# A change to a kernel

A Trainium2 kernel in Tile. Each change is traced through the code before it is run; then its result is given, and at the end why.

## The inputs

From the reference program:

~~~python
D_MODEL = 1024
BATCH = 1
SEQ = 512
DEPTH = 1
CHUNK = 64
EPS = 1e-6
D_A = D_MODEL
CONV_A = 3
D_B = D_MODEL
LRU_HEADS = 16
LRU_BW = D_B // LRU_HEADS
CONV_B = 4
LRU_C = 8.0
D_C = D_MODEL
RWKV_HEAD = 64
RWKV_HEADS = D_C // RWKV_HEAD
R_W = 64
R_A = 64
R_V = 32
R_G = 128
LNX_EPS = RWKV_HEAD * 1e-5
D_FF = 4 * D_MODEL
N_BRANCH = 3
COLS_A = 3 * D_A
COLS_B = 2 * D_B
COLS_GATE = N_BRANCH * D_MODEL
COLS_C = 3 * D_C + R_W + R_A + R_G
N_IN = COLS_A + COLS_B + COLS_GATE + COLS_C
DEPTH_2 = 2
GRID_W = 64
Q_BLOCK = 128
ROPE_THETA = 10000.0
MLA_HEADS = 8
MLA_Q_LORA = 512
MLA_KV_LORA = 256
MLA_NOPE = 64
MLA_ROPE = 32
MLA_V = 64
GQA_Q_HEADS = 8
GQA_KV_HEADS = 2
GQA_HEAD_DIM = 64
DIFF_HEADS = 8
DIFF_QK = 64
DIFF_V = 2 * DIFF_QK
REL_BUCKETS = 32
REL_MAX_DIST = 128
MOE_GROUPS = 4
MOE_EXPERTS_PER_GROUP = 8
MOE_EXPERTS = MOE_GROUPS * MOE_EXPERTS_PER_GROUP
MOE_TOP_K = 2
MOE_HIDDEN = 512
MOE_BLOCK = 128
AB_IN = sum(AB_SPLITS)
C_OUT = DIFF_HEADS * DIFF_V
def setup_inputs(seed=0):
    out = dict(first_inputs(seed))
    for name, value in second_inputs(seed + 1).items():
        if name != "x":
            out[name + "_2"] = value
    return out
def setup_inputs(seed=0):
    import zlib
    import numpy as np
    out = dict(_drawn_inputs(seed))
    spreads = {}
    factors = {'merge_b': 8.0,
     'lru_conv_b': 5.93,
     'lru_ba': 8.0,
     'lru_bi': 8.0,
     'rwkv_w2': 8.0,
     'rwkv_a0': 3.889,
     'rwkv_a2': 3.914,
     'rwkv_kk': 3.74,
     'rwkv_ka': 3.554,
     'rwkv_lnx_g': 3.142,
     'rwkv_lnx_b': 8.0,
     'norm_mix_2': 8.0,
     'norm_ffn_2': 4.076,
     'ab_q_a_norm_2': 8.0,
     'ab_w_qb_2': 3.135,
     'ab_kv_a_norm_2': 8.0,
     'ab_mla_qn_2': 8.0,
     'ab_mla_kn_2': 8.0,
     'ab_gqa_qn_2': 8.0,
     'ab_gqa_kn_2': 8.0,
     'c_qn_2': 8.0,
     'c_kn_2': 8.0,
     'c_lam_q1_2': 6.641,
     'c_lam_k1_2': 3.791,
     'c_lam_q2_2': 5.016,
     'c_lam_k2_2': 200.0,
     'c_subln_2': 8.0,
     'moe_b_group_2': 5.707,
     'moe_b_expert_2': 7.805}
    for name, (base, spread) in spreads.items():
        noise = np.random.default_rng([zlib.crc32(name.encode()), seed]).standard_normal(out[name].shape)
        drawn = base * np.exp(spread * noise) if base else spread * noise
        out[name] = __import__('jax').numpy.asarray(drawn.astype(out[name].dtype))
    for name, factor in factors.items():
        out[name] = (out[name] * factor).astype(out[name].dtype)
    return out
~~~

## The kernel

This version passes the check below. Parts that the changes do not touch are left out, as marked.

~~~python
import math
from contextlib import ExitStack
import numpy as np
import concourse.bass as bass
import concourse.tile as tile
from concourse import mybir
F32 = mybir.dt.float32
F32R = mybir.dt.float32r
I32 = mybir.dt.int32
AF = mybir.ActivationFunctionType
ALU = mybir.AluOpType
AX = mybir.AxisListType
PSUM = bass.MemoryType.PSUM
DRAM = bass.MemoryType.DRAM
P = 128
T = 512
D = 1024
NJ = D // P
# ... lines 19 to 37 left out
def lay_out_first(i):
# ... lines 39 to 45 left out
    for t in range(4):
        vec[f"cb{t}"] = g("lru_conv_w")[0, t]
# ... lines 48 to 87 left out
class Ctx:
    pass
def split3(nc, hi, lo, full, eng_lo=None):
    nc.scalar.activation(hi, full, AF.Copy)
    (eng_lo or nc.vector).tensor_tensor(lo, full, hi.bitcast(F32), op=ALU.subtract)
# ... lines 93 to 111 left out
def weights(nc, K):
    while len(K.got) < 2 and K.plan:
        src, gate = K.plan.pop(0)
# ... lines 115 to 123 left out
        split3(nc, wh, wl, raw)
        K.got.append((wh, wl))
    return K.got.pop(0)
# ... lines 127 to 133 left out
def channels(nc, K, ps, xn, gain, shift=None, tmp=None):
    for k in range(NJ):
        pt = to_channels(nc, K, ps, xn, k)
        if shift is None:
            nc.scalar.activation(K.hh[:, k], pt, AF.Copy, scale=gain(k))
            nc.vector.scalar_tensor_tensor(K.hl[:, k], pt, gain(k), K.hh[:, k].bitcast(F32), op0=ALU.mult, op1=ALU.subtract)
        else:
# ... lines 141 to 143 left out
            nc.gpsimd.tensor_scalar(K.hl[:, k], t, 1.0, shift(k), op0=ALU.mult, op1=ALU.add)
        yield
def need(K, k):
    while K.chunks is not None and K.n_chunks <= k + AHEAD:
        if next(K.chunks, 0) == 0:
# ... lines 149 to 152 left out
def first_block(tc, K, d, stage=9, dbg=None):
# ... lines 154 to 168 left out
    hh, hl = K.hh, K.hl
# ... lines 170 to 178 left out
    V = lambda n, j: pv[:, VI[n] * NJ + j: VI[n] * NJ + j + 1]
# ... lines 180 to 242 left out
    def dense(idx, name):
        assert order.pop(0) == idx
# ... lines 245 to 247 left out
        for k in range(NJ):
            need(K, k)
            mm3(nc, o, wh[:, k], wl[:, k], hh[:, k], hl[:, k], k == 0, k == NJ - 1)
# ... lines 251 to 254 left out
    def step():
        for e in list(sides):
            e[1] -= 1
            if e[1] <= 0:
                n = next(e[0], -1)
# ... lines 260 to 275 left out
    for out, h, g in ((xz, slice(0, 64), slice(64, P)), (xa, slice(64, P), slice(0, 64))):
# ... lines 277 to 284 left out
    split3(nc, xgh, xgl, xg)
# ... lines 286 to 293 left out
    def wpart(src, name):
# ... lines 295 to 298 left out
        split3(nc, h, lo, t)
        return h, lo
    def low_rank(o, src, name, x, h):
        wh, wl = wpart(src, name)
        nc.tensor.matmul(o, wh, x, start=True, stop=False)
        nc.tensor.matmul(o, wl[h], x[h], start=False, stop=True, tile_position=(h.start, 0))
# ... lines 305 to 319 left out
    def rkv(j, st):
# ... lines 321 to 328 left out
        low_rank(z, d["w2"][:, j * P:(j + 1) * P], "w2", xz, slice(0, 64))
# ... lines 330 to 332 left out
        low_rank(az, d["a2"][:, j * P:(j + 1) * P], "a2", xa, slice(64, P))
# ... lines 334 to 362 left out
        def rest():
# ... lines 364 to 375 left out
            yield 4
# ... lines 377 to 382 left out
            for hb in range(2):
                if hb:
                    yield
                pm = psx.tile([P, 8, 2 * L], F32, tag="x", name="pm")
                for c8 in range(8):
                    if c8 == 4:
                        yield
                    c = hb * 8 + c8
                    for h in range(2):
                        q = slice(64 * h, 64 * h + 64)
                        nc.tensor.matmul(pm[q, c8], bk[q, c].rearrange("p a l -> p (a l)"),
                                         ar[q, :, c], start=True, stop=True,
                                         tile_position=(64 * h, 64 * h))
                nc.vector.tensor_tensor(MT[:, hb * 8:hb * 8 + 8], pm, mask.unsqueeze(1).to_broadcast([P, 8, 2 * L]), op=ALU.mult)
            for h in range(2):
                q = slice(64 * h, 64 * h + L)
                nc.sync.dma_start(st["ad"][jj, h].rearrange("c s t -> s c t"), MT[q, :, 0:L])
            yield
            for hb in range(2):
                if hb:
                    yield
                pb = psx.tile([P, 8, 64], F32, tag="x", name="pb")
                for c8 in range(8):
                    if c8 == 4:
                        yield
                    c = hb * 8 + c8
                    for h in range(2):
                        q = slice(64 * h, 64 * h + 64)
                        nc.tensor.matmul(pb[q, c8], bk[q, c].rearrange("p a l -> p (a l)"), ident[q, q], start=True, stop=True,
                                         tile_position=(64 * h, 64 * h))
                nc.scalar.activation(BK[:, hb * 8:hb * 8 + 8], pb, AF.Copy)
            yield
            for hb in range(2):
                if hb:
                    yield
                pb = psx.tile([P, 8, 64], F32, tag="x", name="pvt")
                for c8 in range(8):
                    if c8 == 4:
                        yield
                    c = hb * 8 + c8
                    for h in range(2):
                        q = slice(64 * h, 64 * h + 64)
                        o = slice(64 * h + 32, 64 * h + 64)
                        nc.tensor.matmul(pb[o, c8], vs[q, c * L:(c + 1) * L], cen[q, q], start=True, stop=True,
                                         tile_position=(64 * h, 64 * h + 32))
                for h in range(2):
                    o = slice(64 * h + 32, 64 * h + 64)
                    nc.scalar.activation(st["vz"][o, hb * 8:hb * 8 + 8, jj], pb[o], AF.Copy)
            yield
# ... lines 432 to 436 left out
            yield
            MV = rk.tile([P, 2, 4, 64], F32, tag="MV", name="MV", bufs=2)
            pb = [psx.tile([P, 4, 64], F32, tag="x", name="pmv") for _ in range(2)]
            for g in range(4):
                if g == 2:
                    yield
                for c4 in range(4):
                    c = 4 * g + c4
                    for h in range(2):
                        o2 = slice(64 * h + 32, 64 * h + 64)
                        nc.tensor.matmul(pb[h][32 * c4:32 * c4 + 32, g], MT[o2, c, 0:L], st["vz"][o2, c, jj], start=True, stop=True,
                                         tile_position=(64 * h + 32, 32 * c4))
# ... lines 449 to 456 left out
        def then():
            yield from rest()
            if jj == NB - 1:
                side(batch(j // NB))
        side(then())
# ... lines 462 to 464 left out
        at = tp.tile([2 * n, L, L], F32, tag="at", name="at", bufs=1)
# ... lines 466 to 488 left out
    def apply_solved(st):
        for jj in range(NB):
            if jj:
                yield
            TT, AM, MV, MT = (st[n][jj] for n in ("TT", "AM", "MV", "MT"))
            for c4 in range(4):
                if c4:
                    yield
                r = slice(32 * c4, 32 * c4 + 32)
                pt = psx.tile([P, 4, 96], F32, tag="x", name="pta")
                for g in range(4):
                    for h in range(2):
                        q, o = slice(64 * h, 64 * h + 64), slice(64 * h, 64 * h + 32)
                        nc.tensor.matmul(pt[q, g, 0:L], AM[r, g, q], TT[r, h, g], start=True, stop=True, tile_position=(32 * c4, 64 * h))
                        nc.tensor.matmul(pt[o, g, L:], TT[r, h, g], MV[r, h, g], start=True, stop=True, tile_position=(32 * c4, 64 * h))
                nc.vector.tensor_copy(MT[:, c4:NCH:4, 0:L], pt[:, :, 0:L])
                for h in range(2):
                    o = slice(64 * h, 64 * h + 32)
                    nc.scalar.activation(st["vz"][o, c4:NCH:4, jj], pt[o, :, L:], AF.Copy)
    def chain(st):
        Vz = st["vz"]
        u0 = None
        ys = [psx.tile([P, T], F32, tag="y", name="y") for _ in range(NB)]
        heads = [(jj, h, slice(64 * h, 64 * h + 64)) for jj in range(NB) for h in range(2)]
        for c in range(NCH):
            uv = Vz[:, c]
            if c:
                for jj, h, q in heads:
                    nc.tensor.matmul(psr[64 * h:64 * h + 32, 0, jj], st["MT"][jj][q, c, 0:L], u0[q, jj], start=True, stop=True,
                                     tile_position=(64 * h, 64 * h))
                uv = tp.tile([P, NB, 64], F32, tag="uv", name="uv")
                nc.vector.tensor_tensor(uv, psr[:, 0], Vz[:, c], op=ALU.add)
            if c < NCH - 1:
                for jj, h, q in heads:
                    nc.tensor.matmul(psr[q, 1, jj], st["BK"][jj][q, c], uv[q, jj], start=True, stop=True,
                                     tile_position=(64 * h, 64 * h))
# ... lines 525 to 531 left out
            for jj, h, q in heads:
                oo = ys[jj][q, c * L:(c + 1) * L]
                if c:
                    nc.tensor.matmul(oo, u0[q, jj], st["ar"][jj][q, 1, c], start=True, stop=False, tile_position=(64 * h, 64 * h))
                nc.tensor.matmul(oo, uv[q, jj], st["MT"][jj][q, c, L:], start=c == 0, stop=True, tile_position=(64 * h, 64 * h))
# ... lines 537 to 539 left out
    def rwkv_out(j, st, y):
# ... lines 541 to 544 left out
        yield 2
        rb = head_sums(sq, blk2m, 64 * 1e-5, ALU.add)
        yield 4
# ... lines 548 to 554 left out
        yield
        while j not in m_d:
            yield
        m_ = reload_m(j)
        while j not in gc:
            yield
        nc.vector.scalar_tensor_tensor(ysb, gc.pop(j), 1.0, ysb, op0=ALU.add, op1=ALU.mult)
        nc.gpsimd.tensor_tensor(m_, m_, ysb, op=ALU.add)
        m_t[j] = m_
        if j < NJ - 2:
            nc.sync.dma_start(dm[j], m_)
    dm = K.dram.tile([NJ, P, T], F32, name="dm")
    def reload_m(j):
        m_ = wtile("m")
        nc.sync.dma_start(m_, dm[j])
        return m_
# ... lines 571 to 574 left out
    def lru(j, u, r_):
# ... lines 576 to 588 left out
        for _ in range(3):
# ... lines 590 to 598 left out
        yield
    def abg(j):
# ... lines 601 to 620 left out
        for t in range(3):
            nc.vector.scalar_tensor_tensor(u, xb[:, t:t + T], V(f"cb{t}", j), u, op0=ALU.mult, op1=ALU.add)
# ... lines 623 to 634 left out
        m_ = wtile("m")
        nc.vector.scalar_tensor_tensor(m_, t, 1.0, ya, op0=ALU.add, op1=ALU.mult)
        if dbg and "qa" in dbg:
            nc.sync.dma_start(dbg["qa"][j], m_)
# ... lines 639 to 642 left out
        nc.gpsimd.tensor_tensor(m_, m_, hb, op=ALU.add)
        nc.sync.dma_start(dm[j], m_)
# ... lines 645 to 651 left out
    def batch(b):
        st = sts[b]
        solve(st)
        yield 32
        yield from apply_solved(st)
        yield
        ys = chain(st)
        yield 30
        for j in range(NB):
            side(rwkv_out(NB * b + j, st, ys[j]))
            yield 4
# ... lines 663 to 673 left out
    while sides:
        step()
    for j, (tag, shape, bufs) in enumerate([("AM", [P, 4, P], 2)] * 2 + [("MV", [P, 2, 4, 64], 2)] * 2 + [("wc", [P, NCH, L + 1], 1), ("wi", [P, NCH, L + 1], 1)]):
# ... lines 677 to 682 left out
    for j in range(NJ):
        nc.scalar.activation(hh[:, j], m_t[j], AF.Copy, scale=0.5)
        nc.vector.scalar_tensor_tensor(hl[:, j], m_t[j], 0.5, hh[:, j].bitcast(F32), op0=ALU.mult, op1=ALU.subtract)
# ... lines 686 to 706 left out
    def tick():
# ... lines 708 to 710 left out
        for _ in range(1 + n_tick[0] % 2):
            next(side, None)
# ... lines 713 to 715 left out
    def rows_product(w, n, lhs, first_row=0, accs=(psa, psa), done=None):
        for half in range(2):
            acc = [accs[half].tile([P, T], F32, tag="acc" if accs[half] is psa else "mm", name="acc") for _ in range(4)]
            for i in range(n // 2):
                wh, wl = weights(nc, K)
                tick()
                for b in range(4):
                    t = slice(b * P, (b + 1) * P)
                    for q in range(2):
                        ah, al = lhs(2 * i + q)
                        c = slice(q * T, (q + 1) * T)
# ... lines 727 to 750 left out
    rows_product(d["w_out"], NJ, lambda k: (hh[:, k], hl[:, k]), accs=(ps, psa), done=scaled)
# ... lines 752 to 754 left out
    def up(g):
        gh = gp.tile([P, G, T], F32R, tag="gh", name="gh")
        gl = gp.tile([P, G, T], F32R, tag="gl", name="gl")
        for q in range(G):
# ... lines 759 to 761 left out
            for k in range(NJ):
                need(K, k)
                c = slice(k * P, (k + 1) * P)
                mm3(nc, o, wh[:, c], wl[:, c], hh[:, k], hl[:, k], k == 0, k == NJ - 1)
# ... lines 766 to 768 left out
            split3(nc, gh[:, q], gl[:, q], r)
        return gh, gl
    s1, s2 = sums(K, "x"), sums(K, "z")
    def final(b, half):
        c = slice(half * T, (half + 1) * T)
# ... lines 774 to 788 left out
    for g in range(4):
        nxt = up(g + 1) if g < 3 else None
        if g == 3:
            for _ in side:
                pass
# ... lines 794 to 797 left out
    if "ada_w" in d:
        for _ in mod_channels(nc, K, ps, xn, 0, 0, xnp):
            pass
# ... lines 801 to 818 left out
def lay_out_second(i):
# ... lines 820 to 828 left out
    mq, mk, gq, gk = (g(f"ab_{n}")[0] for n in ("mla_qn", "mla_kn", "gqa_qn", "gqa_kn"))
# ... lines 830 to 832 left out
    rot = np.concatenate([mq[64:], mk[64:]] + [np.concatenate([v[32 * a:32 * a + 32] for v in (gq, gq, gk)]) for a in range(2)])
# ... lines 834 to 846 left out
def ada(tc, K, d, tp, ps):
# ... lines 848 to 860 left out
    for l in range(2):
        mod = K.cg.tile([P, 6, NJ], F32, name=f"mod{l}")
        for q in range(6):
            acc = tp.tile([P, D], F32, tag="adac", name="adac", bufs=2)
            for k in range(NJ):
                yield
# ... lines 867 to 872 left out
            for h in range(2):
                if h:
                    yield
# ... lines 876 to 919 left out
def tok_product(nc, K, psa, n, kper, nk, lhs, done=None):
    acc = [psa.tile([P, T], F32, tag="acc", name="acc")[:, :n] for _ in range(4)]
    for i in range(nk // kper):
        wh, wl = weights(nc, K)
        for b in range(4):
            t = slice(b * P, (b + 1) * P)
            for q in range(kper):
                k = i * kper + q
                ah, al = lhs(k)
                c = slice(q * n, (q + 1) * n)
# ... lines 930 to 938 left out
def residual(nc, K, psa, x, lhs, ss, side):
    n_ = [0]
    for half in range(2):
        c = slice(half * T, (half + 1) * T)
# ... lines 943 to 949 left out
def scores(nc, S, qT, kT, rows, t):
    kw = dict(tile_position=(rows.start, 0)) if rows.stop - rows.start <= 64 else {}
# ... lines 952 to 954 left out
def pipeline(n, stages):
    last = max(lag for lag, _ in stages)
# ... lines 957 to 960 left out
def attention_ab(tc, K, d, dbg=None):
# ... lines 962 to 974 left out
    hlhs = lambda k: (K.hh[:, k], K.hl[:, k])
# ... lines 976 to 1084 left out
    def ahead(n):
# ... lines 1086 to 1097 left out
    def soft(n):
        u, b = n // 4, n % 4
        S = pss.tile([P, T], F32, tag="S", name="S")
        scores(nc, S, qTs[u], kTs[u], slice(64 * (u % 2), 64 * (u % 2) + 64) if u < 8 else slice(0, 96), slice(b * P, (b + 1) * P))
# ... lines 1102 to 1119 left out
    def values(n):
# ... lines 1121 to 1124 left out
        for k in range(4):
            for i in range(2):
                v = vg[:, k, j // 2] if j < 4 else va[:, k, 2 * (j - 4) + i]
                nc.tensor.matmul(o[64 * i:64 * i + 64], v, PTs[2 * j + i][:, k], start=k == 0, stop=k == 3, tile_position=(0, 64 * i))
        j = (j + 4) % 8
        nc.scalar.activation(K.hh[:, j], o, AF.Copy)
        nc.vector.tensor_tensor(K.hl[:, j], o, K.hh[:, j].bitcast(F32), op=ALU.subtract)
    pipeline(64, [(0, ahead), (0, soft), (0, side), (3, turn), (4, values)])
# ... lines 1133 to 1139 left out
def finish_mixer(tc, K, l, lhs):
    nc = tc.nc
    open_moe(tc, K, l)
    with tc.tile_pool(name=f"psao{l}", bufs=4, space=PSUM, reuse_waits="tile") as psa, \
            tc.tile_pool(name=f"pslo{l}", bufs=1, space=PSUM, reuse_waits="tile") as psl:
# ... lines 1145 to 1147 left out
NE = 32
CAP = 64
FIXED = 4
MORE = 27
BIG = 1.0e6
def moe_constants():
    tri = (np.arange(P)[:, None] < np.arange(P)[None, :]).astype(np.float32) - 1
    reset = np.tile((np.arange(4 * NE) % 4 != 0).astype(np.float32)[None], (P, 1))
# ... lines 1156 to 1158 left out
    e64 = np.tile(64 * np.arange(NE, dtype=np.float32)[None], (P, 1))
    return dict(mo_t=np.ascontiguousarray(np.concatenate([tri, im8, e64, reset], 1)), mo_c=np.ascontiguousarray(np.concatenate([iota, sp], 1)))
def lay_out_moe(i):
# ... lines 1162 to 1164 left out
    for l in range(2):
        w = np.concatenate([g("moe_w_group")[l], g("moe_w_expert")[l].transpose(1, 0, 2).reshape(D, NE)], 1)
        w = np.concatenate([w, np.zeros((D, 28), w.dtype)], 1)
        wr.append(w.reshape(NJ, P, 64).transpose(1, 0, 2))
        br.append(np.concatenate([g("moe_b_group")[l], g("moe_b_expert")[l].reshape(NE)]))
    return dict(mo_wr=np.ascontiguousarray(np.stack(wr)), mo_br=np.ascontiguousarray(np.stack(br)),
                moe_w_up=g("moe_w_up"), moe_w_down=g("moe_w_down"))
def open_moe(tc, K, l):
    nc, d = tc.nc, K.d
    K.es_moe, K.es_ew = ExitStack(), ExitStack()
    K.cm = cm = K.es_moe.enter_context(tc.tile_pool(name=f"cm{l}", bufs=1, reuse_waits="tile"))
    K.ew = K.es_ew.enter_context(tc.tile_pool(name=f"ew{l}", bufs=K.new, reuse_waits="tile"))
# ... lines 1177 to 1181 left out
def router(nc, K, l, ps):
    mc, wr, br = K.moe
    V, S_ = nc.vector, nc.scalar
# ... lines 1185 to 1187 left out
    pl = [ps.tile([P, 4, 36], F32, tag="pl", name="pl", bufs=2) for _ in range(3)]
    part = K.cm.tile([P, 4, 36], F32, name="part")
    K.logits = le, lg = K.cm.tile([P, 4, NE], F32, name="le"), K.cm.tile([P, 4, 4], F32, name="lg")
# ... lines 1191 to 1198 left out
        V.tensor_tensor(br, br, o, op=ALU.add)
        V.tensor_tensor(wr, wr, gain.unsqueeze(2).to_broadcast([P, NJ, 64]), op=ALU.mult)
# ... lines 1201 to 1208 left out
    def mult(half, b):
        o = pl[half + b // 3 if half else 0][:, b]
        if half:
            nc.tensor.matmul(o, K.ident, part[:, b], start=True, stop=False)
        for k in range(4):
            nc.tensor.matmul(o, turned[b][:, k], wr[:, 4 * half + k, 0:36], start=half == 0 and k == 0, stop=k == 3)
        if half == 0 and b == 3:
            V.tensor_copy(part, pl[0])
# ... lines 1217 to 1241 left out
def moe(tc, K, d, l, dbg=None):
# ... lines 1243 to 1246 left out
    cm, ew = K.cm, K.ew
# ... lines 1248 to 1251 left out
    px = pool(f"px{l}", 2, space=PSUM, side="left")
    pu = pool(f"pu{l}", 1, space=PSUM, side="left")
    pd = pool(f"pd{l}", 1, space=PSUM, side="left")
    gk = pool(f"gk{l}", 2)
    t1 = pool1(f"mt{l}")
    V, G_, S_ = nc.vector, nc.gpsimd, nc.scalar
    mc, wr, br = K.moe
    iota, sp = mc[:, :256], mc[:, 256:272]
    mt = t1.tile([P, P + 8 + 5 * NE], F32, name="mt")
    nc.sync.dma_start(mt, d["mo_t"])
    tri, im8, e64, reset = mt[:, :P], mt[:, P:P + 8], mt[:, P + 8:P + 8 + NE], mt[:, P + 8 + NE:]
    gain, shift, wg = K.router
    hhv = K.hh.rearrange("p k t -> p (k t)").rearrange("p (b f) -> p b f", f=D)
    hlv = K.hl.rearrange("p k t -> p (k t)").rearrange("p (b f) -> p b f", f=D)
# ... lines 1266 to 1271 left out
    for b in range(4):
        for h in range(2):
            c = slice(h * T, (h + 1) * T)
            if b < 2:
                G_.tensor_scalar(hhv[:, b, c], x[:, b, c], rr[b], 0.0, op0=ALU.mult, op1=ALU.add)
# ... lines 1277 to 1280 left out
            else:
                t = t1.tile([P, T], F32, tag="tab", name="lo")
                G_.tensor_scalar(t, x[:, b, c], rr[b], 0.0, op0=ALU.mult, op1=ALU.add)
                G_.tensor_tensor(hlv[:, b, c], t, hhv[:, b, c].bitcast(F32), op=ALU.subtract)
    n_ = [0]
    def tl(*sh, keep=False):
        n_[0] += 1
        return (cm if keep else t1).tile([P, *sh], F32, name=f"rt{n_[0]}")
    def bc(t, *sh):
        return t.to_broadcast([P, *sh])
    le, lg = K.logits
    le = le.rearrange("p b (g e) -> p (b g) e", e=8)
    def first_max(v, m, n):
        mx = tl(m)
        V.tensor_reduce(mx, v, axis=AX.X, op=ALU.max)
        q = tl(m, n)
        V.tensor_tensor(q, v, bc(mx.unsqueeze(2), m, n), op=ALU.is_equal)
        V.tensor_tensor(q, q, bc(im8[:, :n].unsqueeze(1), m, n), op=ALU.mult)
        mn = tl(m)
        V.tensor_reduce(mn, q, axis=AX.X, op=ALU.min)
        V.tensor_tensor(q, bc(im8[:, :n].unsqueeze(1), m, n), bc(mn.unsqueeze(2), m, n), op=ALU.is_equal)
        return mx, q
    m1, oh1 = first_max(le, 16, 8)
    V.scalar_tensor_tensor(le, oh1, -1e30, le, op0=ALU.mult, op1=ALU.add)
    gmx, ohg = first_max(lg, 4, 4)
    m2, oh2 = first_max(le, 16, 8)
    ohs = tl(16, 8)
    V.tensor_tensor(ohs, oh1, oh2, op=ALU.add)
    og = bc(ohg.unsqueeze(3), 4, 4, 8)
    As = tl(NE, 4)
    v4 = lambda t: t.rearrange("p (b g) e -> p b g e", g=4)
    V.tensor_tensor(As.rearrange("p (g e) b -> p b g e", e=8), v4(ohs), og, op=ALU.mult)
    inc_ = tl(NE, 4)
    V.tensor_tensor_scan(inc_.rearrange("p e b -> p (e b)"), reset, As.rearrange("p e b -> p (e b)"), 0.0, op0=ALU.mult, op1=ALU.add)
    pc = px.tile([P, 5, NE], F32, tag="c", name="pc")
    nc.tensor.matmul(pc[:, 0:4].rearrange("p a e -> p (a e)"), tri, As.rearrange("p e b -> p (e b)"), start=True, stop=False)
    nc.tensor.matmul(pc[:, 0:4].rearrange("p a e -> p (a e)"), K.ones, inc_.rearrange("p e b -> p (e b)"), start=False, stop=True)
    rank = pc[:, 0:4].rearrange("p a e -> p (a e)").rearrange("p (e b) -> p e b", b=4)
    A = tl(2, 4, NE)
    for i, oh in enumerate((oh1, oh2)):
        V.tensor_tensor(A[:, i].rearrange("p b (g e) -> p b g e", e=8), v4(oh), og, op=ALU.mult)
    far, sl_ = tl(NE, 4), tl(NE, 4)
    V.tensor_scalar(far, rank, float(CAP), BIG, op0=ALU.is_ge, op1=ALU.mult)
    V.tensor_tensor(sl_, rank, bc(e64.unsqueeze(2), NE, 4), op=ALU.add)
    V.tensor_tensor(far, far, sl_, op=ALU.add)
    prod = tl(2, 4, NE)
    slot, slot2 = tl(2, 4, keep=True), tl(2, 4, keep=True)
    by = lambda t: bc(t.rearrange("p e b -> p b e").unsqueeze(1), 2, 4, NE)
    V.tensor_tensor(prod, A, by(far), op=ALU.mult)
    V.tensor_reduce(slot, prod, axis=AX.X, op=ALU.add)
    def gather(g, xe):
        Gm = gk.tile([P, 4, 256], F32R, tag="Gm", name="Gm", bufs=1)
        sg = slot
        if g:
            sg = K.small.tile([P, 2, 4], F32, tag="sg", name="sg")
            V.tensor_scalar(sg, slot2, -256.0 * g, None, op0=ALU.add)
        for b in range(4):
# ... lines 1338 to 1343 stand in the diff
            for i in range(2):
                c = slice((2 * k2 + i) * P, (2 * k2 + i + 1) * P)
                for b in range(4):
                    nc.tensor.matmul(o[:, i], hhv[:, b, c], Gm[:, b], start=b == 0, stop=False)
                    nc.tensor.matmul(o[:, i], hlv[:, b, c], Gm[:, b], start=False, stop=b == 3)
            for i in range(2):
                modulate(S_ if i else V, t[:, i], o[:, i], 2 * k2 + i)
            xe.append(t)
            yield
    def load_e(src, e, i):
        t = ew.tile([P, 2, D], F32, tag="ew", name="ew")
        rows = slice(2 * i * P, (2 * i + 2) * P)
        if isinstance(e, int):
            nc.sync.dma_start(t, src[l, e, rows].rearrange("(k p) f -> p k f", p=P))
        else:
            nc.sync.dma_start(t, src[l, bass.ds(e, 1), rows].rearrange("o (k p) f -> p (o k) f", p=P))
        return t
    def pair_experts(q):
# ... lines 1362 to 1367 stand in the diff
        o = [pu.tile([P, T], F32, tag=f"u{h}", name=f"u{h}") for h in range(2)]
        for i in range(4):
            step(i)
            ws = [load_e(d["moe_w_up"], e, i) for e in es2]
# ... lines 1372 to 1377 stand in the diff
                        nc.tensor.matmul(o[h][s], xe[i][:, kk, c0 + 64 * z:c0 + 64 * z + 64], ws[z][:, kk, h * T:(h + 1) * T],
                                         start=k == 0, stop=k == NJ - 1, tile_position=(0, 64 * z))
        return o, held
    ge = tl(4, 4)
    V.tensor_tensor(ge, lg, bc(gmx.unsqueeze(2), 4, 4), op=ALU.subtract)
    S_.activation(ge, ge, AF.Exp)
    gs = tl(4)
    V.tensor_reduce(gs, ge, axis=AX.X, op=ALU.add)
    e2 = tl(4, 4)
    V.tensor_tensor(e2, m2.rearrange("p (b g) -> p b g", g=4), m1.rearrange("p (b g) -> p b g", g=4), op=ALU.subtract)
    V.tensor_tensor(e2, e2, ohg, op=ALU.mult)
    d2 = tl(4)
    V.tensor_reduce(d2, e2, axis=AX.X, op=ALU.add)
    S_.activation(d2, d2, AF.Exp)
    gate = tl(2, 4, keep=True)
    V.scalar_tensor_tensor(gs, d2, 1.0, gs, op0=ALU.add, op1=ALU.mult)
    V.reciprocal(gate[:, 0], gs)
    V.tensor_tensor(gate[:, 1], gate[:, 0], d2, op=ALU.mult)
    rows, grow = K.rows, gp.tile([P, 2, T], F32, name="grow")
    def turn(n, src, q, dst):
        o = px.tile([P, T], F32, tag="c", name="rowt")
        for b in range(4):
            nc.tensor.matmul(o[:, b * P:(b + 1) * P], src[:, q, b:b + 1].to_broadcast([P, P]), K.ident, start=True, stop=True)
        if n % 2:
            S_.activation(dst, o, AF.Copy)
        else:
            V.tensor_copy(dst, o)
    tabi = cm.tile([P, 16], I32, name="tabi")
    seat = cm.tile([P, NE], I32, name="seat")
    oslot = tl(2, 4, keep=True)
    def past():
        pn = px.tile([P, NE], F32, tag="c", name="pn")
        nc.tensor.matmul(pn, K.ones, inc_[:, :, 3], start=True, stop=True)
        cnt = tl(NE)
        V.tensor_copy(cnt, pn)
        top, es, mine, seats = tl(1), tl(1), tl(NE), tl(NE)
        V.scalar_tensor_tensor(mine, e64, float(CAP * FIXED), cnt, op0=ALU.is_ge, op1=ALU.mult)
        V.tensor_reduce(top, mine, axis=AX.X, op=ALU.max)
        V.scalar_tensor_tensor(mine, mine, top, e64, op0=ALU.is_equal, op1=ALU.mult)
        V.tensor_reduce(es, mine, axis=AX.X, op=ALU.max)
        V.tensor_scalar(mine, e64, es, None, op0=ALU.is_equal)
        V.tensor_scalar(top, es, -1.0, float(CAP * MORE), op0=ALU.mult, op1=ALU.add)
        V.tensor_scalar(seats, mine, top, None, op0=ALU.mult)
        V.tensor_tensor(seats[:, MORE:MORE + 1], seats[:, MORE:MORE + 1], top, op=ALU.subtract)
        V.tensor_tensor(prod, A, bc(seats.unsqueeze(1).unsqueeze(1), 2, 4, NE), op=ALU.mult)
        move = tl(2, 4)
        V.tensor_reduce(move, prod, axis=AX.X, op=ALU.add)
        V.tensor_tensor(slot2, slot, move, op=ALU.add)
        V.tensor_tensor(seats, seats, e64, op=ALU.add)
        V.tensor_scalar(seat, seats, 1.0 / CAP, None, op0=ALU.mult)
        nb = tl(NE)
        V.tensor_scalar(nb, cnt, float(CAP), None, op0=ALU.is_gt)
        for m in range(2, 8):
            V.scalar_tensor_tensor(nb, cnt, float(CAP * m), nb, op0=ALU.is_gt, op1=ALU.add)
        own, nbm = tl(1), tl(NE)
        V.tensor_tensor(nbm, nb, mine, op=ALU.mult)
        V.tensor_reduce(own, nbm, axis=AX.X, op=ALU.max)
        V.tensor_scalar(own, own, 1.0, None, op0=ALU.max)
        V.tensor_tensor(nb, nb, nbm, op=ALU.subtract)
        inc = tl(NE)
        V.tensor_tensor_scan(inc, nb, nb, 0.0, op0=ALU.add, op1=ALU.bypass)
        V.tensor_scalar(inc, inc, own, None, op0=ALU.add)
        exc = tl(NE)
        V.tensor_tensor(exc, inc, nb, op=ALU.subtract)
        V.tensor_scalar(mine, mine, -1.0, 1.0, op0=ALU.mult, op1=ALU.add)
        V.tensor_tensor(exc, exc, mine, op=ALU.mult)
        V.tensor_scalar(exc, exc, float(CAP), -float(CAP), op0=ALU.mult, op1=ALU.add)
        tab = t1.tile([P, T], F32, tag="tab", name="tab").rearrange("p (a e) -> p a e", e=NE)
        V.tensor_tensor(tab, bc(inc.unsqueeze(1), 16, NE), bc(iota[:, 0:16].unsqueeze(2), 16, NE), op=ALU.is_le)
        tabr = tl(16)
        V.tensor_reduce(tabr, tab, axis=AX.X, op=ALU.add)
        V.tensor_scalar(es, es, 1.0 / CAP, None, op0=ALU.mult)
        V.tensor_scalar(nbm[:, 0:16], iota[:, 0:16], own, es, op0=ALU.is_lt, op1=ALU.mult)
        V.tensor_tensor(tabr, tabr, nbm[:, 0:16], op=ALU.add)
        V.tensor_scalar(tabr, tabr, float(NE - 1), None, op0=ALU.min)
        V.tensor_copy(tabi[:, 0:15], tabr[:, 1:16])
        V.tensor_scalar(tabi[:, 15:16], inc[:, NE - 1:NE], -1.0, None, op0=ALU.add)
        V.tensor_tensor(sl_, rank, bc(exc.unsqueeze(2), NE, 4), op=ALU.add)
        V.tensor_scalar(far, rank, float(CAP), BIG, op0=ALU.is_lt, op1=ALU.mult)
        V.tensor_tensor(sl_, sl_, far, op=ALU.subtract)
        V.tensor_tensor(prod, A, by(sl_), op=ALU.mult)
        V.tensor_reduce(oslot, prod, axis=AX.X, op=ALU.add)
    g2b = K.grow
# ... lines 1461 to 1466 stand in the diff
            past()
            for q in range(2):
                turn(q, slot2, q, rows[:, q])
        if i == 2:
            for q in range(2):
                turn(q + 1, gate, q, grow[:, q])
    hidden = up(0, pair_experts(0), xe, step)
    es1.close()
    sp64 = K.cm.tile([P, 1], F32, name="sp64")
    V.tensor_copy(sp64[0:64], sp[0:64, 0:1])
    V.tensor_scalar(sp64[64:128], sp[64:128, 0:1], -64.0, None, op0=ALU.add)
    keep = dict(sp64=sp64, oslot=oslot, orow=rows, grow=grow, iota=iota, sp=sp, g2b=g2b, tabi=tabi, hhv=hhv, hlv=hlv, modulate=modulate)
    wk = pool(f"wk{l}", 2)
    def slots_of(places, GT, tmp, gs1):
        for i in range(2):
            V.scalar_tensor_tensor(tmp, rows[:, i], places, grow[:, i], op0=ALU.is_equal, op1=ALU.mult, accum_out=gs1[:, i:i + 1])
# ... lines 1483 to 1500 stand in the diff
        S_.activation(aT, pt, AF.Copy)
        down = more(held) if more else None
        o = [pd.tile([P, T], F32, tag=f"d{h}", name=f"d{h}") for h in range(2)]
        for i in range(2):
            ws = [load_e(d["moe_w_down"], e, i) for e in es2]
            for kk in range(2):
                k = 2 * i + kk
                for h in range(2):
                    for z in range(2):
                        s = slice(64 * z, 64 * z + 64)
                        nc.tensor.matmul(o[h][s], aT[:, k, s], ws[z][:, kk, h * T:(h + 1) * T],
# ... lines 1512 to 1518 stand in the diff
        gs = K.small.tile([P, 2], F32, tag="gs1", name="gso")
        GT = m_["GT"] = gk.tile([P, T], F32R, tag="xe0", name="GTo", bufs=1)
        slots_of(sp64, GT, wk.tile([P, T], F32, tag="sl", name="tmo", bufs=1), gs)
        for q in range(2):
            turn(q, slot2, q, rows[:, q])
        u = [pu.tile([P, T], F32, tag=f"u{a}", name=f"uo{a}")[:, :256] for a in range(2)]
        for k in range(NJ):
            for a in range(2):
                for z in range(2):
                    nc.tensor.matmul(u[a][64 * z:64 * z + 64], xo[:, k], held[k // 2][:, k % 2, a * T + z * 256:a * T + z * 256 + 256],
                                     start=k == 0, stop=k == NJ - 1, tile_position=(0, 64 * z))
        sl = wk.tile([P, T], F32, tag="sl", name="slo", bufs=1)[:, :256]
        S_.activation(sl, u[0], AF.Silu)
        V.scalar_tensor_tensor(sl, u[1], gs[:, 0:1], sl, op0=ALU.mult, op1=ALU.mult)
# ... lines 1533 to 1539 stand in the diff
            for kk in range(2):
                for z in range(2):
                    nc.tensor.matmul(y[64 * z:64 * z + 64], aT[:, kk, 64 * i:64 * i + 64], w[:, kk, z * T:(z + 1) * T],
                                     start=i == 0 and kk == 0, stop=i == 1 and kk == 1, tile_position=(0, 64 * z))
        return down
    m_ = {}
    def more_out():
        y = gk.tile([P, T], F32, tag="xe1", name="ys", bufs=1)
        yh = gk.tile([P, T], F32R, tag="xe2", name="yho", bufs=1)
        yl = gk.tile([P, T], F32R, tag="xe3", name="ylo", bufs=1)
        for h in range(2):
            q = slice(64 * h, 64 * h + 64)
# ... lines 1552 to 1589 stand in the diff
    K.es_ew.close()
    overflow(tc, K, d, l, keep | dict(xo=xo))
    es_g.close()
    if l == 0:
        open_wp(tc, K, 1)
    K.es_moe.close()
def gather_more(nc, K, og, iota, hhv, hlv, modulate, xo, new_gm, new_xr, new_ps):
    V, S_ = nc.vector, nc.scalar
    Gm = new_gm()
    for b in range(4):
        V.tensor_scalar(Gm[:, b], iota[:, :64], og[:, 0, b:b + 1], None, op0=ALU.is_equal)
    for b in range(4):
        V.scalar_tensor_tensor(Gm[:, b], iota[:, :64], og[:, 1, b:b + 1], Gm[:, b].bitcast(F32), op0=ALU.is_equal, op1=ALU.add)
    for h in range(2):
        o = new_ps()
        for b in range(4):
            for i, w in enumerate((hhv, hlv)):
                nc.tensor.matmul(o[:64], Gm[:, b], w[:, b, h * T:(h + 1) * T], start=b == 0 and i == 0, stop=b == 3 and i == 1)
        xr = new_xr()[:64]
        S_.activation(xr, o[:64], AF.Copy)
        o = new_ps().rearrange("p (c e) -> p c e", e=P)[:, :, :64]
        for c in range(4):
            nc.tensor.transpose(o[:, c], xr[:, c * P:(c + 1) * P], K.ident[:64, :64])
        for c in range(4):
            modulate(V if h else S_, xo[:, 4 * h + c], o[:, c], 4 * h + c)
def overflow(tc, K, d, l, k_):
    nc = tc.nc
    V, G_, S_ = nc.vector, nc.gpsimd, nc.scalar
    x = K.x
    oslot, orow, grow, iota, sp, g2b, tabi, hhv, hlv = (k_[n] for n in ("oslot", "orow", "grow", "iota", "sp", "g2b", "tabi", "hhv", "hlv"))
    xe = k_["xo"]
    modulate = k_["modulate"]
    es = ExitStack()
    pool = lambda name, bufs=1, **k: es.enter_context(tc.tile_pool(name=name, bufs=bufs, reuse_waits="tile", **k))
    off = k_["sp64"]
    cm = pool(f"oc{l}", side="right")
    sp64 = cm.tile([P, 2], F32, name="sp64")
    V.tensor_copy(sp64[:, 0:1], off)
    V.memset(sp64[:, 1:2], 0.0)
    def block(it):
        with tc.tile_pool(name=f"ow{l}", bufs=6, reuse_waits="tile") as ow, \
                tc.tile_pool(name=f"ok{l}", bufs=1, reuse_waits="tile") as wk, \
                tc.tile_pool(name=f"op{l}", bufs=2, space=PSUM, reuse_waits="tile") as ps, \
                tc.tile_pool(name=f"oq{l}", bufs=1, space=PSUM, reuse_waits="tile") as pq:
            e = nc.values_load(tabi[0:1, 0:15][0:1, bass.ds(it, 1)], engines=(mybir.EngineType.SP,), min_val=0, max_val=NE - 1)
            def load_e(src, i):
                t = ow.tile([P, 2, D], F32, tag="ow", name="ow")
                nc.sync.dma_start(t, src[l, bass.ds(e, 1), 2 * i * P:(2 * i + 2) * P].rearrange("o (k p) f -> p (o k) f", p=P))
                return t
            V.tensor_scalar(sp64[:, 1:2], sp64[:, 1:2], float(CAP), None, op0=ALU.add)
            sg = wk.tile([P, 2, 4], F32, name="sg")
            V.tensor_scalar(sg, oslot, sp64[:, 1:2], None, op0=ALU.subtract)
            gather_more(nc, K, sg, iota, hhv, hlv, modulate, xe, lambda: wk.tile([P, 4, 64], F32R, name="Gm"),
                        lambda: wk.tile([P, T], F32, tag="xr", name="xr", bufs=2), lambda: pq.tile([P, T], F32, tag="y", name="xg"))
            spq = wk.tile([P, 1], F32, name="spq")
            V.tensor_tensor(spq, sp64[:, 0:1], sp64[:, 1:2], op=ALU.add)
            gs = wk.tile([P, 2], F32, name="gs")
            GT = wk.tile([P, T], F32R, name="GT")
            tm = wk.tile([P, T], F32, name="tm")
# ... lines 1649 to 1652 left out
            V.scalar_tensor_tensor(GT, orow[:, 1], spq, tm, op0=ALU.is_equal, op1=ALU.add)
            u = [pq.tile([P, T], F32, tag=f"u{a}", name=f"u{a}")[:, :256] for a in range(2)]
            for i in range(4):
                w = load_e(d["moe_w_up"], i)
                for kk in range(2):
                    k = 2 * i + kk
                    for a in range(2):
                        for z in range(2):
                            nc.tensor.matmul(u[a][64 * z:64 * z + 64], xe[:, k], w[:, kk, a * T + z * 256:a * T + z * 256 + 256],
                                             start=k == 0, stop=k == NJ - 1, tile_position=(0, 64 * z))
            sl = wk.tile([P, 256], F32, name="sl")
            S_.activation(sl, u[0], AF.Silu)
            V.scalar_tensor_tensor(sl, u[1], gs[:, 0:1], sl, op0=ALU.mult, op1=ALU.mult)
            pt = ps.tile([P, 2, P], F32, tag="x", name="aT")
            for c in range(2):
                nc.tensor.transpose(pt[:, c], sl[:, c * P:(c + 1) * P], K.ident)
            aT = wk.tile([P, 2, P], F32, name="aT")
            S_.activation(aT, pt, AF.Copy)
            y = pq.tile([P, T], F32, tag="y", name="y")
            for i in range(2):
                w = load_e(d["moe_w_down"], i)
                for kk in range(2):
                    for z in range(2):
                        nc.tensor.matmul(y[64 * z:64 * z + 64], aT[:, kk, 64 * i:64 * i + 64], w[:, kk, z * T:(z + 1) * T],
                                         start=i == 0 and kk == 0, stop=i == 1 and kk == 1, tile_position=(0, 64 * z))
            ys = wk.tile([P, T], F32, name="ys")
            yh = wk.tile([P, T], F32R, name="yh")
            yl = wk.tile([P, T], F32R, name="yl")
            for h in range(2):
                q = slice(64 * h, 64 * h + 64)
                V.tensor_tensor(ys[q], y[q], g2b[q, h * T:(h + 1) * T], op=ALU.mult)
            split3(nc, yh, yl, ys)
            for b in range(4):
                for h in range(2):
                    q = slice(64 * h, 64 * h + 64)
                    o = ps.tile([P, T], F32, tag="c", name="cb", bufs=3)
                    t = GT[q, b * P:(b + 1) * P]
                    nc.tensor.matmul(o, t, yh[q], start=True, stop=False, tile_position=(64 * h, 0))
                    nc.tensor.matmul(o, t, yl[q], start=False, stop=True, tile_position=(64 * h, 0))
                    c = slice(h * T, (h + 1) * T)
# ... lines 1693 to 1720 left out
def bias_rows(tc, K, d, wtile, ps):
# ... lines 1722 to 1726 left out
    for h in range(2):
        c = slice(h * T, (h + 1) * T)
# ... lines 1729 to 1731 left out
        nc.tensor.matmul(o[:8], rb[:32, :8], oh[:32], start=True, stop=True, tile_position=(0, 0))
# ... lines 1733 to 1735 left out
def c_constants(nc, K, d, tp):
    V, S_ = nc.vector, nc.scalar
# ... lines 1738 to 1752 left out
def mixer_c(tc, K, d, dbg=None):
    nc = tc.nc
    V, G_, S_ = nc.vector, nc.gpsimd, nc.scalar
# ... lines 1756 to 1769 left out
    hlhs = lambda k: (K.hh[:, k], K.hl[:, k])
    with tc.tile_pool(name="cxn", bufs=1, reuse_waits="tile") as xp:
# ... lines 1772 to 1777 left out
        for _ in mod_channels(nc, K, ps, xn, l, 0, xp):
            pass
# ... lines 1780 to 1791 left out
        V.scalar_tensor_tensor(lo, pt, g, h.bitcast(F32), op0=ALU.mult, op1=ALU.subtract)
        return h, lo
    st = {}
    def prepare(h, ps):
        gi = h // 4
        e = slice(h % 4 * 128, h % 4 * 128 + 128)
# ... lines 1798 to 1807 left out
    for gi in range(2):
        for wi, nm in ((0 + gi, "q"), (2 + gi, "k"), (4 + gi, "v")):
# ... lines 1810 to 1826 left out
            while len(later) > (0 if nm == "v" else 4):
                tv, rr = later.pop(0)
                G_.tensor_tensor(tv, tv, rr.unsqueeze(2).to_broadcast([P, 8, 64]), op=ALU.mult)
# ... lines 1830 to 1837 left out
    def ahead(n):
        if n % 4 == 2 and n // 4 < 7:
            prepare(n // 4 + 1, pst)
    def soft(n):
        c, b = st[n // 4], n % 4
        t = slice(b * P, (b + 1) * P)
        pr = []
        sm = K.small.tile([P, 2], F32, tag="sm", name="sm", bufs=4)
        for s in range(2):
            S = pss.tile([P, T], F32, tag="S", name="S")
            scores(nc, S, c.qT, c.kT, slice(64 * s, 64 * s + 64), t)
# ... lines 1849 to 1851 left out
            G_.tensor_scalar(mx, mx, -1.0, 0.0, op0=ALU.mult, op1=ALU.add)
# ... lines 1853 to 1858 left out
        V.scalar_tensor_tensor(c.A[b], pr[1], rho, pr[0], op0=ALU.mult, op1=ALU.add)
# ... lines 1860 to 1867 left out
    def values(n):
# ... lines 1869 to 1877 left out
        c.on = tp.tile([P, 4, P], F32, tag="on", name="on")
# ... lines 1879 to 1884 left out
        G_.tensor_tensor(c.on, c.on, rr.unsqueeze(2).to_broadcast([P, 4, P]), op=ALU.mult)
    def finish(n):
# ... lines 1887 to 1893 left out
        V.scalar_tensor_tensor(K.hl[:, h], pt, sub, K.hh[:, h].bitcast(F32), op0=ALU.mult, op1=ALU.subtract)
    pipeline(32, [(0, ahead), (0, soft), (1, turn), (2, values), (5, finish)])
# ... lines 1896 to 1905 left out
def program(tc, d, out):
    nc = tc.nc
    with ExitStack() as es:
# ... lines 1909 to 1922 left out
        K.hl = hp.tile([P, NJ, T], F32R, name="hl")
# ... lines 1924 to 1945 left out
~~~

## The check

Each version is built for the chip and then run in the instruction-level simulator with its race detector on. The run must end, and the outputs must be finite and agree with the reference within bounds. A version can fail by a data race, a semaphore race, a deadlock, NaN or inf, wrong values, a read of memory that it has not written, or a refusal by the build. The simulator fills memory that was never written with NaN and refuses most reads of bytes that still belong to an earlier tile. Tile gives a tile its slot at its first write; tiles of one tag take their slots in the order in which the code first writes them, while other ready work may be reordered; a deadlock over slots is found when the kernel is built.

## Change 1, to the kernel above

~~~diff
--- before.py
+++ after.py
@@ -1338,6 +1338,7 @@
             V.tensor_scalar(Gm[:, b], iota, sg[:, 0, b:b + 1], None, op0=ALU.is_equal)
         for b in range(4):
             V.scalar_tensor_tensor(Gm[:, b], iota, sg[:, 1, b:b + 1], Gm[:, b].bitcast(F32), op0=ALU.is_equal, op1=ALU.add)
+        yield
         for k2 in range(4):
             t = gk.tile([P, 2, 256], F32, tag=f"xe{k2}", name="xe", bufs=1)
             o = px.tile([P, 2, 256], F32, tag="x", name="xg")
@@ -1362,6 +1363,7 @@
         if 2 * q < FIXED:
             return 2 * q, 2 * q + 1
         return [nc.values_load(seat[0:1, e:e + 1], engines=(mybir.EngineType.SP,), min_val=0, max_val=NE - 1) for e in (2 * q, 2 * q + 1)]
+    late = []
     def up(q, es2, xe, step=lambda i: None):
         held = []
         c0 = (q % 2) * P
@@ -1372,6 +1374,8 @@
             held.append(ws[1])
             for kk in range(2):
                 k = 2 * i + kk
+                if 1 < k < 7 and late:
+                    late.pop(0)()
                 for h in range(2):
                     for z in range(2):
                         s = slice(64 * z, 64 * z + 64)
@@ -1461,6 +1465,7 @@
     gate_rows(nc, K, g2b, l, 1)
     xe = []
     rows0 = gather(0, xe)
+    next(rows0)
     def step(i):
         next(rows0)
         if i == 1:
@@ -1483,18 +1488,21 @@
         V.tensor_tensor(gs1[:, 0:1], gs1[:, 0:1], gs1[:, 1:2], op=ALU.add)
         V.tensor_scalar(tmp, rows[:, 0], places, None, op0=ALU.is_equal)
         V.scalar_tensor_tensor(GT, rows[:, 1], places, tmp, op0=ALU.is_equal, op1=ALU.add)
-    def pair(q, xe, more=None):
+    def pair(q, xe, between, more=None):
         es2 = pair_experts(q)
         gs1 = K.small.tile([P, 2], F32, tag="gs1", name="gs1")
-        GT = wk.tile([P, T], F32R, tag="GT", name="GT", bufs=1)
-        yh = wk.tile([P, 2, T], F32R, tag="yh", name="yh", bufs=1)
+        GT = wk.tile([P, T], F32R, tag="GT", name="GT")
         aT = wk.tile([P, 4, P], F32, tag="aT", name="aT", bufs=1)
-        sl = wk.tile([P, T], F32, tag="sl", name="sl", bufs=1)
         tmp = wk.tile([P, T], F32, tag="sl", name="tmp", bufs=1)
         slots_of(sp[:, q:q + 1], GT, tmp, gs1)
         o, held = up(q, es2, xe) if q else hidden
+        sl = wk.tile([P, T], F32, tag="sl", name="sl", bufs=1)
         S_.activation(sl, o[0], AF.Silu)
         V.scalar_tensor_tensor(sl, o[1], gs1[:, 0:1], sl, op0=ALU.mult, op1=ALU.mult)
+        while late:
+            late.pop(0)()
+        for _ in between:
+            pass
         pt = px.tile([P, 4, P], F32, tag="x", name="aT")
         for k in range(4):
             nc.tensor.transpose(pt[:, k], sl[:, k * P:(k + 1) * P], K.ident)
@@ -1512,7 +1520,7 @@
                                          start=k == 0, stop=k == 3, tile_position=(0, 64 * z))
             if down:
                 down(i, ws[1])
-        return GT, yh, o
+        return GT, o
     def more(held):
         for q in range(2):
             turn(q, oslot, q, rows[:, q])
@@ -1533,7 +1541,7 @@
         pt = px.tile([P, 4, P], F32, tag="x", name="aTo")[:, :2]
         for c in range(2):
             nc.tensor.transpose(pt[:, c], sl[:, c * P:(c + 1) * P], K.ident)
-        aT = gk.tile([P, 2, P], F32, tag="Gm", name="aTo", bufs=1)
+        aT = gk.tile([P, 2, P], F32, tag="xe1", name="aTo", bufs=1)
         S_.activation(aT, pt, AF.Copy)
         y = m_["y"] = pu.tile([P, T], F32, tag="u0", name="yo")
         def down(i, w):
@@ -1552,38 +1560,48 @@
             V.tensor_tensor(y[q], m_["y"][q], g2b[q, h * T:(h + 1) * T], op=ALU.mult)
         split3(nc, yh, yl, y)
         return yh, yl
-    def combine(GT, yh, o, also=None):
-        for h in range(2):
+    def combine(GT, o, also=None):
+        yhl, extra = [], []
+        def part(h, b):
             c = slice(h * T, (h + 1) * T)
-            y = wk.tile([P, T], F32, tag="sl", name="y", bufs=1)
-            yl = wk.tile([P, T], F32R, tag="yl", name="yl", bufs=1)
-            V.tensor_tensor(y, o[h], g2b[:, c], op=ALU.mult)
-            split3(nc, yh[:, h], yl, y, eng_lo=None if also else G_)
-            if also and h == 0:
-                also = also()
-            for b in range(4):
-                t = GT[:, b * P:(b + 1) * P]
-                ob = px.tile([P, T], F32, tag="c", name="cb")
-                nc.tensor.matmul(ob, t, yh[:, h], start=True, stop=False)
-                nc.tensor.matmul(ob, t, yl, start=False, stop=not also)
-                if also:
-                    q = slice(64 * h, 64 * h + 64)
-                    t = m_["GT"][q, b * P:(b + 1) * P]
-                    for i in range(2):
-                        nc.tensor.matmul(ob, t, also[i][q], start=False, stop=i == 1, tile_position=(64 * h, 0))
-                V.tensor_tensor(x[:, b, c], x[:, b, c], ob, op=ALU.add)
+            if b == 0:
+                y = wk.tile([P, T], F32, tag="sl", name="y", bufs=1)
+                yhl[:] = (wk.tile([P, T], F32R, tag="y" + n, name="y" + n, bufs=1) for n in "hl")
+                V.tensor_tensor(y, o[h], g2b[:, c], op=ALU.mult)
+                split3(nc, *yhl, y, eng_lo=G_)
+                if also and h == 0:
+                    extra[:] = also()
+            t = GT[:, b * P:(b + 1) * P]
+            ob = px.tile([P, T], F32, tag="c", name="cb")
+            nc.tensor.matmul(ob, t, yhl[0], start=True, stop=False)
+            nc.tensor.matmul(ob, t, yhl[1], start=False, stop=not extra)
+            if extra:
+                q = slice(64 * h, 64 * h + 64)
+                t = m_["GT"][q, b * P:(b + 1) * P]
+                for i in range(2):
+                    nc.tensor.matmul(ob, t, extra[i][q], start=False, stop=i == 1, tile_position=(64 * h, 0))
+            V.tensor_tensor(x[:, b, c], x[:, b, c], ob, op=ALU.add)
+        late.extend(lambda h=h, b=b: part(h, b) for h in range(2) for b in range(4))
     xo = wg
-    for g in range(8):
-        if g:
-            xe = []
-            for _ in gather(g, xe):
-                pass
-        if g == MORE // 4:
+    for q in range(NE // 2):
+        ahead, then = [], xe
+        if q % 2 and q < NE // 2 - 1:
+            then = []
+            ahead = gather(q // 2 + 1, then)
+            next(ahead)
+        here = q == MORE // 2
+        if q == MORE // 2 - 1:
             gather_more(nc, K, oslot, iota, hhv, hlv, modulate, xo, lambda: gk.tile([P, 4, 256], F32R, tag="Gm", name="Gmo", bufs=1)[:, :, :64],
                         lambda: wk.tile([P, T], F32, tag="sl", name="xro", bufs=1), lambda: px.tile([P, T], F32, tag="x", name="xgo"))
-        for i in range(2):
-            here = 2 * g + i == MORE // 2
-            combine(*pair(2 * g + i, xe, more if here else None), more_out if here else None)
+        combine(*pair(q, xe, [] if here else ahead, more if here else None), more_out if here else None)
+        if here:
+            while late:
+                late.pop(0)()
+        for _ in ahead:
+            pass
+        xe = then
+    while late:
+        late.pop(0)()
     for q in range(2):
         turn(q, oslot, q, rows[:, q])
     es.close()
~~~

### Trace

1. The hunks in order.
 - `gather` gains a bare `yield` after Gm is built and before the k2 loop (tag Gm, bufs=1).
 - `late = []` is defined before `up`.
 - `up` pops one closure at each k with `1 < k < 7`.
 - `next(rows0)` is called once before `step` is defined.
 - `pair` takes `between`. GT goes from one to two slots, `yh` leaves the function, `sl` is taken after `up`, and `late` and then `between` are drained before the transposes. It returns `GT, o`.
 - `aTo` moves from tag Gm to tag xe1.
 - `combine` becomes eight closures `part(h, b)`, with yh and yl each [P, T], and `eng_lo=G_` always.
 - The driver loop runs over q = 0..15, starts gather q//2+1 on odd q below 15, and drains `late` at q = 13 and at the end.

2. Generator counts. `gather` now yields 1 + 4 times. The first `next(rows0)` builds Gm. `step(0)` then runs k2=0 and appends xe[0] before `up` reads `xe[i]` with i=0, and `step(3)` appends xe[3]. That is one block per step. The `past()` call at i == 1 still precedes any `slot2` read, since gather(1) starts at q=1. `late` is empty during the hoisted `up(0, ...)`, so `1 < k < 7 and late` does nothing there.

3. Driver by hand.
 - q=0: ahead is [], then is xe, and the hidden product is used.
 - q=1: gather(1) builds its Gm, `up(1)` reads the old xe, `between` fills the new list, and `xe = then`.
 - q=11: gather(6).
 - q=12: `gather_more`, with xe from gather(6).
 - q=13: gather(7), with `between` empty; its blocks come after the drain.
 - q=14 and 15 use gather(7), and q=15 starts nothing.
 Every pair uses gather q//2, which matches the old `2 * g + i`. The second loop over an exhausted generator is empty.

4. Late count. Eight parts are queued after each pair. In the next `up`, k=2,3,4,5 run (0,0) to (0,3) and k=6 runs (1,0). The remaining (1,1), (1,2), (1,3) run at `while late` after `sl` is computed. Pair 15's eight parts run after the loop and before `es.close()`, so no part outlives its pool. Each `combine` call makes its own `yhl`, `extra`, `o` and `GT`, and `h=h, b=b` binds the indices.

5. Can GT(q) overwrite GT(q-1) while late parts still read it? `slots_of` writes GT(q) at the start of pair q, when the parts of q-1 are pending. `wk = pool(f"wk{l}", 2)` with no bufs override on GT gives two slots. The slot GT(q) takes held GT(q-2), whose last reader ran inside pair q-1. The alternation holds for q=0,1,2 and for 13,14,15.

6. Are the PSUM outputs d0 and d1 reused too early? Each tag has one slot. Pair q-1's `o[0]` is read in part (0,0) and `o[1]` in part (1,0), both during `up(q)`. Pair q first writes its own d0 and d1 in the down loop, after `while late` is empty. For pair 0 nothing is pending. The reads precede the overwrites in code order, and Tile then emits the wait.

7. Tag "sl", one slot. The first-write order in pair q is: tmp in `slots_of`, y for h=0 at k=2, y for h=1 at k=6, then sl at Silu. The readers of tmp end inside `slots_of`, those of each y in `split3`, and those of sl at the transposes. No earlier tile has a reader after the next tile's first write. Moving `sl = wk.tile(...)` below `up` agrees with this, and the second-to-last drain holds only b=1..3, which make no y. The gather in `between` uses tags Gm, sg, xe and x, not sl; the body of `modulate` is left out. At q=12 `xro` also takes sl: pair 11's sl was read by its transposes already, and pair 11's late y tiles come later in pair 12.

8. Tags yh and yl, one slot each. Part (1,0) first writes new tiles after part (0,3) has queued the last readers of the old ones. Part (0,0) of the next pair comes after (1,3). Could this form a cycle with `up`? The late matmuls wait for the VectorE product, the ScalarE copy and the GpSimd subtract. These depend only on d0/d1 and g2b, never on later `up` matmuls, and Silu follows in code. The cb tile's two slots free with the x addition. No loop of waits appears.

9. Legality of the operands. `split3(nc, *yhl, y, eng_lo=G_)` subtracts from y in SBUF into yl in SBUF. The Trainium skill's PSUM page forbids PSUM operands for GpSimd, and none appears here: the read of `o[h]` is VectorE's. The first ob matmul has start=True, and the last has stop=True whether `extra` is empty (`not extra`) or filled (`i == 1`).

10. Accumulation groups now interleave: u0/u1 groups stay open from k=0 to 7 while the cb groups run. The Trainium skill's PSUM page says a `first_mm` clears bits over its own 2 KiB bank on the quadrants it writes. Each [P, T] F32 tile is 2 KiB per partition, exactly one bank, and the tags are separate, so a cb start cannot clear bits of u0 or u1.

11. Tag Gm, one slot. At q=13 gather(7)'s Gm is written before `pair(13)` and read only after the drain. Would `more` have overwritten it? `aTo` no longer uses Gm but xe1. Gmo at q=12 is read by `gather_more`'s matmuls before `next(ahead)` at q=13, and gather(6)'s Gm finished in pair 11. Nothing displaces Gm(7).

12. Tags xe0..xe3 at q=13. GTo (xe0) and aTo (xe1) are written after `up(13)` has read gather(6)'s blocks. The order on xe1 is: gather(6) block 1, aTo, ys, gather(7) block 1. aTo's readers are the `down` matmuls inside `pair`. ys is written in part (0,0), after `pair` returned. The drain under `if here` runs all eight parts, which read `m_["GT"]`, yho and ylo, before `for _ in ahead` writes xe0..xe3. For other odd q, `between` writes xe after `up(q)` read the old blocks.

13. `m_["y"]` sits on u0. It is read by `more_out` in that same drain, before `up(14)` writes u0. The rewritten `rows` affect no pending part, since parts read only finished GT tiles. `es2` lives inside its own pair, and parts use no register.

14. Space in wk: before, GT 2 + yh 4 + yl 2 + aT 2 + sl 2 = 12 KiB; after, GT 4 + yh 2 + yl 2 + aT 2 + sl 2 = 12 KiB. In gk, aTo is 1 KiB in a 2 KiB slot. PSUM tags do not change.

15. Weighing: the riskiest new access is gather(7) beside the overflow block at q=13, where Gm, xe0 and xe1 are shared. It closes through `tag="xe1"` on aTo, `[] if here else ahead`, and the `if here` drain. The deferred GT reads close through the second slot. No step found a fault, so the forecast is that the version passes; what remains is the left-out lines such as `modulate`.

Verdict before the run: it passes the check (chance of passing: 90 in 100).

### Result

The version passed the check.

## Why change 1 passed

A near version deadlocked:

~~~text
DeadlockException: Deadlock detected!
Tile aTo_17182 (needed by I-17183, InstActivation from kernel.py::1545) is waiting for a slot of tag 'Gm' of pool 'gk0' (bufs=1); all of that tag's slots are held by Gm_16967.
Tile cb_17244 (needed by I-17245, InstMatmult from kernel.py::1576) is waiting for a slot of tag 'c' of pool 'px0' (bufs=2); all of that tag's slots are held by cb_17232, cb_17238.
Tile tmp_17390 (needed by I-17391, InstTensorScalarPtr from kernel.py::1487) is waiting for a slot of tag 'sl' of pool 'wk0' (bufs=1); all of that tag's slots are held by y_17256.
[cut]
~~~

From that version to this one:

~~~diff
--- before.py
+++ after.py
@@ -1494,8 +1494,8 @@
         GT = wk.tile([P, T], F32R, tag="GT", name="GT")
         aT = wk.tile([P, 4, P], F32, tag="aT", name="aT", bufs=1)
-        sl = wk.tile([P, T], F32, tag="sl", name="sl", bufs=1)
         tmp = wk.tile([P, T], F32, tag="sl", name="tmp", bufs=1)
         slots_of(sp[:, q:q + 1], GT, tmp, gs1)
         o, held = up(q, es2, xe) if q else hidden
+        sl = wk.tile([P, T], F32, tag="sl", name="sl", bufs=1)
         S_.activation(sl, o[0], AF.Silu)
         V.scalar_tensor_tensor(sl, o[1], gs1[:, 0:1], sl, op0=ALU.mult, op1=ALU.mult)
@@ -1542,5 +1542,5 @@
         for c in range(2):
             nc.tensor.transpose(pt[:, c], sl[:, c * P:(c + 1) * P], K.ident)
-        aT = gk.tile([P, 2, P], F32, tag="Gm", name="aTo", bufs=1)
+        aT = gk.tile([P, 2, P], F32, tag="xe1", name="aTo", bufs=1)
         S_.activation(aT, pt, AF.Copy)
         y = m_["y"] = pu.tile([P, T], F32, tag="u0", name="yo")
~~~

The tightest place is q=13. `next(ahead)` has already written gather(7)'s Gm into the one slot of tag Gm. Because of `[] if here else ahead`, the matmuls that read that Gm are written only after `pair(13)` and the `if here` drain. Between them `more` writes `aTo`. Tile's rule, given with the check, is that a slot is taken at first write, in code order within a tag.

The near version's `aTo` also used tag Gm, so it needed the slot before Gm's readers ran. The message names exactly this: aTo_17182, at an InstActivation, waits for 'Gm', held by Gm_16967. By the second hunk's line numbers, line 1545 is `S_.activation(aT, pt, AF.Copy)`. Those readers cannot all run early: by its call, `modulate` moves their PSUM tiles into xe0 and on, and `GTo` holds xe0 until the drain's matmuls have read it. Those matmuls also need `m_["y"]`, which needs `aTo`. The waits on 'c' and 'sl' are likely downstream of this. The other line that differs, the moved `sl = wk.tile(...)`, changes no first write: `sl` is first written at Silu in both versions.

With `tag="xe1"`, `aTo` follows gather(6)'s block 1, already read by `up(13)`. It precedes ys and gather(7)'s block 1, and its readers, the `down` matmuls, come before both. The near version got no program from the build, so nothing of it reached a chip; no chip run of this version is shown.

The trace in hindsight. The forecast was right. Step 11 decided it, with the xe1 order of step 12.

Step 4: "In the next `up`, k=2,3,4,5 run" does not hold for pair 13: all eight of its parts run in the `if here` drain, as step 12 has it. For the same reason step 5's "whose last reader ran inside pair q-1" fails at q=15, and step 6's "both during `up(q)`" fails at q=14; in both cases the reads come earlier, so the conclusions stand.

Step 8: "The late matmuls wait for" three operations that "depend only on d0/d1 and g2b" is incomplete. Late matmuls also read GT, and pair 13's read `m_["GT"]` and `extra`, hence `m_["y"]` and `aTo`. That was the near version's chain.

Step 7's order leaves out tmo and slo, which take sl in `more` at q=13, after pair 13's sl and before its y tiles. Its "second-to-last drain" that makes no y can only be the `while late` inside `pair`: the `if here` drain makes both y tiles of pair 13.

The result settles the doubt over the left-out `modulate` for this check.

To carry over. When a gather is started early and its reads are held back past a special block, list every tile that block first writes and check that none shares a single-slot tag with the tile still waiting to be read.
